# A change to a kernel

A Trainium2 kernel in Tile. Each change is traced through the code before it is run; then its result is given, and at the end why.

## The inputs

From the reference program:

~~~python
D_MODEL = 1024
BATCH = 1
SEQ = 512
DEPTH = 1
CTX_LEN = 256
GRID_W = 64
S5_WIDTH = 512
S5_GROUP = 16
S5_GROUPS = S5_WIDTH // S5_GROUP
S5_STATE = 64
S5_STEP_MIN = 1e-3
S5_STEP_MAX = 1e-1
N_DIR = 2
CONV_WIDTH = 512
CONV_K = 31
N_BRANCHES = 2
OFF_CONV = S5_WIDTH
OFF_GATE = S5_WIDTH + 2 * CONV_WIDTH
IN_COLS = OFF_GATE + N_BRANCHES * D_MODEL
N_GROUPS = 4
EXPERTS_PER_GROUP = 8
N_EXPERTS = N_GROUPS * EXPERTS_PER_GROUP
TOP_K = 2
D_EXPERT = D_MODEL // 4
N_MOD = 6
NORM_EPS = 1e-6
kernel_name = 'hybrid_s5_conformer_hmoe_dit'
~~~

## The kernel

This version passes the check below. Parts that the changes do not touch are left out, as marked.

~~~python
import math
from contextlib import ExitStack
import concourse.bass as bass
import concourse.tile as tile
from concourse import mybir
from concourse._compat import with_exitstack
from concourse.masks import make_identity
F32 = mybir.dt.float32
F32R = mybir.dt.float32r
BF16 = mybir.dt.bfloat16
I32 = mybir.dt.int32
AF = mybir.ActivationFunctionType
# ... lines 13 to 29 left out
):
    nc = tc.nc
    V, S, G, T, SY = nc.vector, nc.scalar, nc.gpsimd, nc.tensor, nc.sync
    D = 1024
    L, LC = 512, 256
    NL = L + LC
    KD = D // 128
    NG, PS5, CH = 32, 64, 16
    TC = 8
    NCH = 128
    GB = 4
# ... lines 41 to 45 left out
        if dbg is not None and name in dbg:
            SY.dma_start(out=dbg[name], in_=ap)
    const = ctx.enter_context(tc.tile_pool(name="const", bufs=1))
    dram = ctx.enter_context(tc.tile_pool(name="dram", bufs=1, space=DRAM))
    wp = ctx.enter_context(tc.tile_pool(name="wp", bufs=3))
    modp = ctx.enter_context(tc.tile_pool(name="modp", bufs=1))
# ... lines 52 to 61 left out
    def ps_mm(name, p=128):
        return ps.tile([p, 512], F32, tag="mm", name=name, bufs=4)
    def ps_s5(name, p=128):
        return ps.tile([p, 512], F32, tag="s5", name=name, bufs=2)
    def ps_tp(name, p=128):
        return ps.tile([p, 512], F32, tag="tp", name=name, bufs=2)
    def wpair(q, shape, name):
        if q % 4 == 3:
            return [wp.tile([128] + shape, F32R, tag="wx", name=name + t, bufs=2) for t in ("_h", "_l")]
        return [wp.tile([128] + shape, F32R, tag=t, name=name + t, bufs=3) for t in ("wh", "wl")]
    def wraw(name):
        return wp.tile([128, 2048], F32, tag="wr", name=name, bufs=2)
# ... lines 74 to 76 left out
        V.tensor_tensor(o, a, b, op=op)
# ... lines 78 to 81 left out
    ident = const.tile([128, 128], F32, name="ident")
# ... lines 83 to 93 left out
    SY.dma_start(out=cr[0:8], in_=c[0].rearrange("(k p) -> k p", p=128))
    SY.dma_start(out=cr[8:16], in_=c_ctx.rearrange("(k p) -> k p", p=128))
# ... lines 96 to 100 left out
    s5m = s5stack.enter_context(tc.tile_pool(name="s5m", bufs=1, side="right"))
    par = s5stack.enter_context(tc.tile_pool(name="par", bufs=2, side="right"))
# ... lines 103 to 105 left out
        S.dma_start(out=stp[64 * d:64 * d + 64, :], in_=s5_log_step[0, d:d + 1, :].to_broadcast([64, 32]))
    for i, src in enumerate((s5_lam_re, s5_lam_im)):
        S.dma_start(out=lam_n[:, i, :].rearrange("g (d p) -> g d p", d=2), in_=src[0].rearrange("d g p -> g d p"))
    for nm, src, n in (("b_ada", b_ada[0][0:2048], 16), ("g_mix", g_mix[0], 8), ("conv_b", conv_b[0], 4),
                       ("ln_g", conv_ln_g[0], 4), ("ln_b", conv_ln_b[0], 4)):
# ... lines 111 to 127 left out
        SY.dma_start(out=xt[:, 2 * h:2 * h + 2], in_=x[0, 256 * h:256 * h + 256].rearrange("(i p) d -> p i d", p=128))
    wur = []
    def load_wu(i):
        raw = modp.tile([128, KD, 256], F32, tag=("ch", "cl")[i], name="wur")
        SY.dma_start(out=raw, in_=w_in[0][:, 256 * i:256 * i + 256].rearrange("(k p) n -> p k n", p=128))
# ... lines 133 to 139 left out
        SY.dma_start(out=ctok[i], in_=ctx_in[0, 128 * i:128 * i + 128])
    load_wu(1)
    braws, craws = [], []
    for i, (bs, cs_) in enumerate(((s5_b_re, s5_c_re), (s5_b_im, s5_c_im))):
        braw = s5m.tile([64, 1024], F32, tag=("ys", "braw")[i], name="braw", bufs=1)
        SY.dma_start(out=braw, in_=bs[0].rearrange("d g p c -> (d g) (p c)"))
# ... lines 146 to 155 left out
        SY.dma_start(out=dcol[32 * g:32 * g + CH], in_=s5_d[0].rearrange("(b g c) -> g c b", c=CH, g=GB)[g])
# ... lines 157 to 179 left out
        V.tensor_reduce(out=sel32.unsqueeze(2), in_=ident.rearrange("p (c s) -> p s c", c=4), axis=mybir.AxisListType.X, op=ALU.add)
# ... lines 181 to 196 left out
            junk = wp.tile([128, 1024], F32, tag="wh", name="junk", bufs=3)
# ... lines 198 to 215 left out
    def ada_mod(j, n, mrow, ps_=ps_s5):
# ... lines 217 to 221 left out
        if j > 7:
            hs = slice(j - 8, j - 8 + n)
# ... lines 224 to 255 left out
        S.activation(rho8, h1, AF.Exp, scale=8.0)
        V.tensor_tensor(th, lam[:, 1, :], stp, op=ALU.mult)
        V.tensor_scalar(kk, th, 1.0 / TWO_PI, MAGIC, op0=ALU.mult, op1=ALU.add)
        V.tensor_scalar(kk, kk, MAGIC, None, op0=ALU.subtract)
# ... lines 260 to 263 left out
        S.activation(h1, th, AF.Sin, scale=0.5)
        V.tensor_scalar(fr, th, 8.0 / TWO_PI, None, op0=ALU.mult)
        V.tensor_scalar(kk, fr, MAGIC, MAGIC, op0=ALU.add, op1=ALU.subtract)
        V.tensor_tensor(fr, fr, kk, op=ALU.subtract)
        V.tensor_copy(frh, fr)
        V.tensor_tensor(frl, fr, frh.bitcast(F32), op=ALU.subtract)
        V.tensor_tensor(h1, h1, h1, op=ALU.mult)
# ... lines 271 to 281 left out
    def s5_turn():
        for h in range(2):
            hs = slice(16 * h, 16 * h + 16)
# ... lines 285 to 307 left out
        V.tensor_tensor(den, den, t1, op=ALU.add)
# ... lines 309 to 330 left out
        T.matmul(acc, lhsT=wh, rhs=ah, start=start, stop=False)
        T.matmul(acc, lhsT=wh, rhs=al, start=False, stop=False)
        T.matmul(acc, lhsT=wl, rhs=ah, start=False, stop=stop)
    def split(hi, lo, raw):
        S.activation(hi, raw, AF.Copy)
        V.tensor_tensor(lo, raw, hi.bitcast(F32), op=ALU.subtract)
    def wunit(raw, name, q=0):
        hi, lo = wpair(q, list(raw.shape[1:]), name)
# ... lines 339 to 342 left out
        SY.dma_start(out=raw, in_=w[:, c0:c0 + n].rearrange("(k p) n -> p k n", p=128))
# ... lines 344 to 361 left out
    with tc.manual_schedule(engines={mybir.EngineType.PE, mybir.EngineType.Activation, mybir.EngineType.DVE, mybir.EngineType.Pool}):
# ... lines 363 to 382 left out
    ch_ = modp.tile([128, KD, LC], F32R, tag="ch", name="ch_h")
    cl_ = modp.tile([128, KD, LC], F32R, tag="cl", name="ch_l")
    par_r, vbs = {}, {}
    def s5_vb(b):
        gs = slice(GB * b, GB * b + GB)
# ... lines 388 to 397 left out
    def s5_pa(b):
        gs = slice(GB * b, GB * b + GB)
# ... lines 400 to 405 left out
        V.tensor_scalar(tb2, sin, MAGIC, MAGIC, op0=ALU.add, op1=ALU.subtract)
        V.tensor_tensor(sin, sin, tb2, op=ALU.subtract)
        r["cos"], r["sin"] = cos, sin
        cl = [par.tile([128, GB, 9, CH], F32, tag=f"cl{i}", name=f"cl{i}") for i in range(2)]
# ... lines 410 to 422 left out
    def s5_bd(b):
        gs = slice(GB * b, GB * b + GB)
# ... lines 425 to 428 left out
        S.activation(cos, sin, AF.Sin, scale=math.pi)
        S.activation(sin, sin, AF.Sin, scale=2 * PI_IN)
        S.activation(cos, cos, AF.Square)
        c1, c2, cb = -2.0, 1.0, ones[:, 0:1]
        V.tensor_scalar(cos, cos, c1, c2, op0=ALU.mult, op1=ALU.add)
# ... lines 434 to 444 left out
    def s5_pk(b):
        r = par_r[b]
        cl = r["cl"]
# ... lines 448 to 453 left out
        ks = par.tile([128, 16, CH], F32, tag="ks", name="ks", bufs=1)
# ... lines 455 to 459 left out
        SY.dma_start(out=kd[b], in_=ks[:, 0:15])
        m = par.tile([128, GB, 128], F32, tag="m", name="m")
        for g in range(GB):
            src = bass.AP(kd.tensor, kd.offset + (128 * b + 32 * g) * 15 * CH, [[15 * CH, CH], [CH, TC], [1, TC * CH]])
# ... lines 464 to 472 left out
        S.activation(hf, pl_, AF.Identity, scale=gsc[:, k, 0:1], bias=mod[:, k, 0:1])
# ... lines 474 to 483 left out
    def ux_part(k, j):
        wh, wl = (a[:, k, :] for a in wu[j])
        mm3(pu[j], wh, wl, hh[:, k, :], hl[:, k, :], k == 0, k == KD - 1)
    def uc_part(k, j):
        wh, wl = (a[:, k, :] for a in wu[j])
        pcx = puc[j // 2][:, j % 2, :]
        T.matmul(pcx, lhsT=wh, rhs=ch_[:, k, :], start=(k == 0 and j % 2 == 0), stop=False, skip_group_check=True)
        T.matmul(pcx, lhsT=wh, rhs=cl_[:, k, :], start=False, stop=False, skip_group_check=True)
        T.matmul(pcx, lhsT=wl, rhs=ch_[:, k, :], start=False, stop=(k == KD - 1), skip_group_check=True)
# ... lines 493 to 496 left out
        S.dma_start(out=ybuf.rearrange("(p a) d -> p a d", p=64)[:, 4 * j:4 * j + 4], in_=zero.unsqueeze(1).to_broadcast([64, 4, D]))
    MANM = {mybir.EngineType.PE, mybir.EngineType.Activation}
    with tc.manual_schedule(engines=MANM):
# ... lines 500 to 539 left out
        SY.dma_start(out=ud[j], in_=ub)
# ... lines 541 to 546 left out
    def s5_in(b):
# ... lines 548 to 550 left out
        for i in range(2):
            for g in range(GB):
                for d in range(2):
                    T.matmul(pv[i][64 * d:64 * d + 64, g, :], lhsT=r["vt"][i][:, g, 64 * d:64 * d + 64], rhs=ut[:, g, ::1 - 2 * d], start=True, stop=True, skip_group_check=True)
# ... lines 555 to 561 left out
        ett('V')(a3, a3, a4, ALU.subtract)
# ... lines 563 to 567 left out
        for i, src in enumerate((a1, a3)):
            V.tensor_tensor_scan(so[i], rhf, src, 0.0, op0=ALU.mult, op1=ALU.add)
        st = [s5m.tile([128, GB, 64], F32, tag="sst", name=f"st{i}", bufs=4) for i in range(2)]
# ... lines 571 to 573 left out
        V.tensor_tensor(b1, sv[0], co, op=ALU.mult)
        V.tensor_tensor(b2, sv[1], si, op=ALU.mult)
        V.tensor_tensor(b3_, sv[0], si, op=ALU.mult)
        V.tensor_tensor(b4, sv[1], co, op=ALU.mult)
        for d in range(2):
            h = slice(64 * d, 64 * d + 64)
            ett('V')(st[0][h, :, ::1 - 2 * d], b1[h], b2[h], ALU.subtract)
            ett('G')(st[1][h, :, ::1 - 2 * d], b3_[h], b4[h], ALU.add)
        return ut, st
    def s5_read(b, ut, st):
        r = par_r.pop(b)
        pyt = ps_mm("py").rearrange("p (g n) -> p g n", g=GB)
        py = [pyt[64 * (g % 2):64 * (g % 2) + 64, g // 2, :] for g in range(GB)]
        for g2 in range(0, GB, 2):
            for i in range(2):
                for g in (g2, g2 + 1):
                    T.matmul(py[g], lhsT=st[i][:, g, :], rhs=r["cl"][i][:, g, 0:8, :].rearrange("p q h -> p (q h)"),
                             start=(i == 0), stop=False, skip_group_check=True)
            for g in (g2, g2 + 1):
                T.matmul(py[g], lhsT=ut[:, g, 32:96], rhs=r["m"][:, g, :], start=False, stop=True, skip_group_check=True)
        if b % 2 == 0:
            ysb.append(s5m.tile([64, TC, 128], F32, tag="ys", name="ys", bufs=1))
# ... lines 596 to 600 left out
    def s5_out(j):
        pt = ps_tp("pt")
        for t in range(TC):
            T.transpose(pt[:, 64 * t:64 * t + 64], ysb[j][:, t, :], ident[0:64, 0:64])
        y = sm.tile([128, L], F32, tag="yt", name="yt", bufs=1)
        S.activation(y.rearrange("p (c t) -> p c t", t=TC), pt.rearrange("p (t c) -> p c t", t=TC), AF.Copy)
        S.activation(yh[:, j, :], y, AF.Copy)
        V.tensor_tensor(yl[:, j, :], y, yh.bitcast(F32)[:, j, :], op=ALU.subtract)
    vp = [modp.tile([128, 2, ROWS, PADW], F32, tag=t, name=f"vp{t}") for t in ("ch", "cl")]
# ... lines 610 to 622 left out
    def z_split(t):
        if t < len(zt):
            c0, i, _ = zt[t]
            raw = zraw[c0][:, :, 128 * i:128 * i + 128]
            zu[t] = wpair(0, list(raw.shape[1:]), "zu")
            S.activation(zu[t][0], raw, AF.Copy)
            (G if t in ZPOOL else V).tensor_tensor(zu[t][1], raw, zu[t][0].bitcast(F32), op=ALU.subtract)
    def z_tile(t):
# ... lines 631 to 634 left out
        acc = ps_mm("zp")
        for k in range(KD):
            mm3(acc, w[0][:, k, :], w[1][:, k, :], hh[:, k, :], hl[:, k, :], k == 0, k == KD - 1)
        if kind == "a":
            zp.append(acc)
            return
        sg = t2k("sg")
        S.activation(sg, acc, AF.Sigmoid)
        if kind == "b":
            jb = t // 4
            V.scalar_tensor_tensor(vp[jb][:, i, :, HALF:HALF + RW], sg.rearrange("p (r t) -> p r t", r=ROWS), 0.0,
                                   zp.pop().rearrange("p (r t) -> p r t", r=ROWS), op0=ALU.add, op1=ALU.mult)
            conv_taps(2 * jb + i)
        else:
            SY.dma_start(out=gd[2 * kind + i], in_=sg)
# ... lines 650 to 654 left out
    def conv_taps(j):
        src = vp[j // 2][:, j % 2]
        dst = cacc[j // 2][:, j % 2, :].rearrange("p (r t) -> p r t", r=ROWS)
        e = V
        taps.append(lambda: e.tensor_scalar(dst, src[:, :, 0:RW], cwt[:, j, 0:1], col("conv_b", j), op0=ALU.mult, op1=ALU.add))
        for k in range(1, TAPS):
            taps.append(lambda k=k: e.scalar_tensor_tensor(dst, src[:, :, k:k + RW], cwt[:, j, k:k + 1], dst, op0=ALU.mult, op1=ALU.add))
# ... lines 662 to 666 left out
    def ada_load(m):
        if m < 32:
            n, q = divmod(m, 4)
            araw[m] = wp.tile([128, 2, 512], F32, tag="wx", name="wa3", bufs=2)
            SY.dma_start(out=araw[m], in_=w_ada[0][256 * q:256 * q + 256, 2048 + 512 * n:2560 + 512 * n].rearrange("(k p) n -> p k n", p=128))
    def ada_step(m):
# ... lines 673 to 677 left out
        if n in ADA_PE:
            pm = ps_tp("pma")
# ... lines 680 to 689 left out
        for i in range(2):
            k = 2 * q + i
            S.activation(raw[:, i], raw[:, i], AF.Copy, scale=condz[:, k, 8:9])
# ... lines 693 to 695 left out
    def ada_sum(n):
# ... lines 697 to 701 left out
        SY.dma_start(out=bg, in_=rows2(b_ada[0, 2048 + 512 * n:2560 + 512 * n]))
        pr = ps_tp("padr")
        T.matmul(pr[0:np_, 0:w], lhsT=lh, rhs=a[:, 0:w], start=True, stop=True)
        V.tensor_tensor(bg, pr[0:np_, 0:w], bg, op=ALU.add)
        if n in (4, 5):
            gf = t2k("adg", p=np_)[:, 0:w]
            SY.dma_start(out=gf, in_=rows2(g_ffn[0, 512 * (n - 4):512 * (n - 4) + 512]))
            V.scalar_tensor_tensor(bg, bg, 1.0, gf, op0=ALU.add, op1=ALU.mult)
        SY.dma_start(out=rows2(adr[n]), in_=bg)
    def gate_load(ct):
        t = t2k("gl")
        SY.dma_start(out=t, in_=gd[ct])
        return t
    at = [0]
    def ada(n):
        for _ in range(n):
            if at[0] % 4 == 2 and 2 < at[0] <= 32 + 2:
                ada_sum((at[0] - 2) // 4 - 1)
            if at[0] < 32:
                ada_step(at[0])
            at[0] += 1
# ... lines 723 to 729 left out
    with tc.manual_schedule(engines=MANM):
# ... lines 731 to 739 left out
        MID = {"R": lambda b: s5_read(b, *inp.pop(b)), "U": lambda b: s5_ut(b + 2), "P": lambda b: if_(s5_pa, b + 2), "a": lambda b: ada(1),
               "A": lambda b: zt_(3 * b + 3), "B": lambda b: zt_(3 * b + 4), "C": lambda b: zt_(3 * b + 5),
               "O": lambda b: s5_out(b // 2) if b % 2 else None, "D": lambda b: if_(s5_bd, b + 2), "b": lambda b: if_(s5_pv, b + 2),
# ... lines 743 to 760 left out
    e1 = ctx.enter_context(tc.tile_pool(name="e1", bufs=3, reuse_waits="tile"))
    NE, NGR = 32, 4
    NLG = 8 + NE
    NT = L // 128
    U32 = mybir.dt.uint32
    mz = ctx.enter_context(tc.tile_pool(name="mz", bufs=1, reuse_waits="tile"))
    wr_t = mz.tile([128, KD, NLG], F32, name="wr_t")
    G.memset(wr_t, 0.0)
    SY.dma_start(out=wr_t[:, :, 0:4], in_=w_route_group[0].rearrange("(k p) n -> p k n", p=128))
    SY.dma_start(out=wr_t[:, :, 8:NLG], in_=w_route_expert[0].rearrange("(k p) n -> p k n", p=128))
    br_t = mz.tile([128, NLG], F32, name="br_t")
    G.memset(br_t, -3.0e38)
    SY.dma_start(out=br_t[:, 0:4], in_=b_route_group[0:1, :].to_broadcast([128, 4]))
    SY.dma_start(out=br_t[:, 8:NLG], in_=b_route_expert[0:1, :].to_broadcast([128, 32]))
# ... lines 775 to 786 left out
    h2d = dram.tile([L, D], F32, name="h2d")
    x1d = dram.tile([L, D], F32, name="x1d")
# ... lines 789 to 793 left out
    ex = mz.tile([128, NT, 2], F32, name="ex")
    rk = mz.tile([128, NT, 2], F32, name="rk")
    ab = mz.tile([128, NT, 3, NE], BF16, name="ab")
    oh = mz.tile([128, NT, 2, 128], BF16, name="oh")
    rv = mz.tile([128, NT, 2, 2, NE], BF16, name="rv")
    e3 = ctx.enter_context(tc.tile_pool(name="e3", bufs=4, reuse_waits="tile"))
# ... lines 800 to 807 stand in the diff
        if j < 7:
# ... lines 809 to 834 stand in the diff
    post = poststack.enter_context(tc.tile_pool(name="post", bufs=1, side="right", reuse_waits="tile"))
    pmu = ps_tp("pmu")
    for j in range(4):
        T.matmul(pmu, lhsT=ones, rhs=cacc[j // 2][:, j % 2], start=(j == 0), stop=(j == 3))
    mu = t2k("mu")
    S.activation(mu, pmu, AF.Copy, scale=1.0 / 512.0)
    pvr = ps_tp("pvr")
    for j in range(4):
        cj = cacc[j // 2][:, j % 2]
        V.tensor_tensor(cj, cj, mu, op=ALU.subtract)
        sq = t2k("sq")
        S.activation(sq, cj, AF.Square)
        T.matmul(pvr, lhsT=ones, rhs=sq, start=(j == 0), stop=(j == 3))
    rs = t2k("rs")
    S.activation(rs, pvr, AF.Sqrt, bias=eps, scale=1.0 / 512.0)
    V.reciprocal(rs, rs)
    for j in range(4):
        cj = cacc[j // 2][:, j % 2]
        V.tensor_tensor(cj, cj, rs, op=ALU.mult)
        S.activation(cj, cj, AF.Silu, scale=col("ln_g", j), bias=col("ln_b", j))
    mh = post.tile([128, 8, L], F32R, tag="mh", name="mh")
    ml = post.tile([128, 8, L], F32R, tag="ml", name="ml")
    for jb in range(2):
        raw = wraw("wglu").rearrange("p (a k n) -> p a k n", a=2, k=4)
        for a in range(2):
            SY.dma_start(out=raw[:, a], in_=w_glu[0][:, 512 * a + 256 * jb:512 * a + 256 * jb + 256].rearrange("(k p) n -> p k n", p=128))
        u = [wunit(raw[:, a], f"glu{a}") for a in range(2)]
        for i in range(2):
            ada(1)
            pq = []
            for a in range(2):
                p_ = ps_mm("pglu")
                for k in range(4):
                    mm3(p_, u[a][0][:, k, 128 * i:128 * i + 128], u[a][1][:, k, 128 * i:128 * i + 128], yh[:, k, :], yl[:, k, :], k == 0, k == 3)
                pq.append(p_)
            sg = t2k("sgl")
            one, hf_ = 1.0, 0.5
            S.activation(sg, pq[1], AF.Tanh, scale=0.5)
            V.scalar_tensor_tensor(sg, sg, one, pq[0], op0=ALU.add, op1=ALU.mult)
            S.activation(gl_[0][:, 2 * jb + i, :], sg, AF.Copy, scale=hf_)
            V.scalar_tensor_tensor(gl_[1][:, 2 * jb + i, :], sg, hf_, gl_[0].bitcast(F32)[:, 2 * jb + i, :], op0=ALU.mult, op1=ALU.subtract)
    cy = xp.tile([128, 2, 4, L], F32R, tag="x16", name="cy")
    for j in range(4):
        cj = cacc[j // 2][:, j % 2]
        S.activation(cy[:, 0, j, :], cj, AF.Copy)
        V.tensor_tensor(cy[:, 1, j, :], cj, cy.bitcast(F32)[:, 0, j, :], op=ALU.subtract)
    acc = [modp.tile([128, 2048], F32, tag=t, name=f"acc_{t}") for t in ("ch", "cl")]
    def mod_load(h, r):
        SY.dma_start(out=acc[h][:, 1024 * r:1024 * r + 1024], in_=adr[4 * h + 2 * r:4 * h + 2 * r + 2].rearrange("(o n) d -> o (n d)", o=1).to_broadcast([128, 1024]))
# ... lines 884 to 886 left out
    for jb in range(2):
        ua, ub_ = [], []
        raws = [wload(nm, w[0], 512 * jb, k=4, n=512) for nm, w in (("wao", w_a_out), ("wbo", w_b_out))]
        for q in range(2):
            for raw, lst in zip(raws, (ua, ub_)):
                lst.append(wunit(raw[:, :, 256 * q:256 * q + 256], f"wab{q}"))
        for i in range(4):
# ... lines 894 to 896 left out
            for u, ah, al in ((ua, gl_[0], gl_[1]), (ub_, cy[:, 0], cy[:, 1])):
                p_ = ps_mm("pab")
                w_h, w_l = u[i // 2]
                c0 = 128 * (i % 2)
                for k in range(4):
                    mm3(p_, w_h[:, k, c0:c0 + 128], w_l[:, k, c0:c0 + 128], ah[:, k, :], al[:, k, :], k == 0, k == 3)
                pq.append(p_)
# ... lines 904 to 908 left out
            S.activation(mh[:, ct, :], m1, AF.Copy, scale=hf_)
            V.scalar_tensor_tensor(ml[:, ct, :], m1, hf_, mh.bitcast(F32)[:, ct, :], op0=ALU.mult, op1=ALU.subtract)
    ada(35 - at[0])
    for h, r in ((0, 1), (1, 0)):
        mod_load(h, r)
    def logits(plog, src, hf):
        ph = ps_tp("ph")
        for k in range(4):
            T.transpose(ph[:, 128 * k:128 * k + 128], src[:, 128 * k:128 * k + 128], ident)
        ht = t2k("ht")
        S.activation(ht, ph, AF.Copy)
        for k in range(4):
            T.matmul(plog[:, 0:NLG], lhsT=ht[:, 128 * k:128 * k + 128], rhs=wr_t[:, 4 * hf + k, :], start=(hf == 0 and k == 0), stop=(hf == 1 and k == 3))
    def route_const():
        plog = ps_s5("plog")
# ... lines 924 to 927 left out
    def route_half(i, hf):
        if hf == 0:
            xgt[i] = t4k("xgt")
            plogs[i] = ps_s5("plog")
        cs_ = slice(512 * hf, 512 * hf + 512)
        (V if hf else G).tensor_tensor(xgt[i][:, cs_], xr[:, i, cs_], g2[:, cs_], op=ALU.mult)
        logits(plogs[i], xgt[i][:, cs_], hf)
    def route(i):
        rsi = rs2[:, i:i + 1]
        V.tensor_tensor(rsi, ss2[:, i, 0:1], ss2[:, i, 1:2], op=ALU.add)
        S.activation(rsi, rsi, AF.Sqrt, bias=eps, scale=1.0 / D)
        V.reciprocal(rsi, rsi)
        h2 = xgt[i]
        V.scalar_tensor_tensor(h2, h2, rsi, sh2, op0=ALU.mult, op1=ALU.add)
# ... lines 942 to 946 left out
        V.max(out=mxs[:, i, 0], in_=lg[:, 0:8])
        V.max_index(out=mi[:, 0:8], in_max=mxs[:, i, 0], in_values=lg[:, 0:8])
# ... lines 949 to 953 left out
        V.max(out=mxs[:, i, 1], in_=mlg)
        V.max_index(out=mi[:, 8:16], in_max=mxs[:, i, 1], in_values=mlg)
        V.tensor_copy(ex[:, i, :], mi[:, 8:10])
        a2 = ab[:, i, 0:2, :]
        V.tensor_tensor(a2, io128[:, 0:NE].unsqueeze(1).to_broadcast([128, 2, NE]), ex[:, i, :].unsqueeze(2).to_broadcast([128, 2, NE]), op=ALU.is_equal)
        V.tensor_tensor(ab[:, i, 2, :], ab[:, i, 0, :], ab[:, i, 1, :], op=ALU.add)
        prk = ps_tp("prk")
        for j in range(i + 1):
            T.matmul(prk[:, 0:NE], lhsT=(onesb if j < i else tri), rhs=ab[:, j, 2, :], start=(j == 0), stop=(j == i))
        for a in range(2):
            V.tensor_tensor(rv[:, i, :, a, :], a2, pos[:, i, :, a].unsqueeze(2).to_broadcast([128, 2, NE]), op=ALU.mult)
        rt = sc_[:, 40:104].rearrange("p (q e) -> p q e", q=2)
        V.tensor_tensor(rt, a2, prk[:, 0:NE].unsqueeze(1).to_broadcast([128, 2, NE]), op=ALU.mult)
        V.tensor_reduce(out=rk[:, i, :].unsqueeze(2), in_=rt, axis=mybir.AxisListType.X, op=ALU.add)
        V.tensor_tensor(oh[:, i], io128.unsqueeze(1).to_broadcast([128, 2, 128]), rk[:, i, :].unsqueeze(2).to_broadcast([128, 2, 128]), op=ALU.is_equal)
    xr = xp.tile([128, 4, D], F32, tag="x16", name="xr")
    SY.dma_start(out=xr, in_=x[0].rearrange("(i p) d -> p i d", p=128))
    for hf in range(2):
        if hf == 1:
            for m in range(5, 7):
                load_p(m)
        uo = []
        for q in range(2):
            raw = wraw("wo").rearrange("p (k n) -> p k n", k=4)
            SY.dma_start(out=raw, in_=w_o[0][512 * q:512 * q + 512, 512 * hf:512 * hf + 512].rearrange("(k p) n -> p k n", p=128))
            for r_ in range(2):
                uo.append(wunit(raw[:, 2 * r_:2 * r_ + 2, :], f"wo{r_}", 2 * q + r_))
        def wo_mm(po, i, k):
            w_h, w_l = uo[k // 2]
            ts_ = slice(128 * i, 128 * i + 128)
            T.matmul(po, lhsT=mh[:, k, ts_], rhs=w_h[:, k % 2, :], start=(k == 0), stop=False)
            T.matmul(po, lhsT=ml[:, k, ts_], rhs=w_h[:, k % 2, :], start=False, stop=False)
            T.matmul(po, lhsT=mh[:, k, ts_], rhs=w_l[:, k % 2, :], start=False, stop=(k == KD - 1))
# ... lines 987 to 992 left out
        if hf == 0:
            pos_ = [ps_mm("po") for i in range(4)]
            for k in range(KD):
# ... lines 996 to 1000 left out
        else:
            for i in range(4):
                route_half(i, 0)
                po = ps_mm("po")
                for k in range(KD):
                    wo_mm(po, i, k)
                wo_out(po, i)
                G.dma_start(out=x1d[128 * i:128 * i + 128], in_=xr[:, i, :])
                route_half(i, 1)
                if i > 0:
                    route(i - 1)
            route(3)
    poststack.close()
# ... lines 1014 to 1020 stand in the diff
    SY.dma_start(out=gt2, in_=adr[6:8].rearrange("(o n) d -> o (n d)", o=1).to_broadcast([128, D]))
    xgs = [mo.tile([128, D], F32, name=f"xg{j}", tag=f"xg{j}", bufs=1) for j in range(NXG)]
    for a_ in xgs:
        G.memset(a_, 0.0)
    pw = mz2.tile([128, NT, 2], F32, name="pw")
    def weights():
        d = mz2.tile([128, NT, 8], F32, name="wd")
        V.tensor_tensor(d[:, :, 0:4], lgs[:, :, 0:4], mxs[:, :, 0, 0:1].to_broadcast([128, NT, 4]), op=ALU.subtract)
        V.tensor_tensor(d[:, :, 4:5], mxs[:, :, 1, 1:2], mxs[:, :, 1, 0:1], op=ALU.subtract)
        S.activation(d[:, :, 0:5], d[:, :, 0:5], AF.Exp)
        V.tensor_reduce(out=d[:, :, 5:6], in_=d[:, :, 0:4], axis=mybir.AxisListType.X, op=ALU.add)
# ... lines 1032 to 1035 left out
    def indices(pt, p, n, name):
        em = mz2.tile([128, 2, n], F32, tag="ixe", name=name + "_e", bufs=1)[0:p]
        t = mz2.tile([128, 2, n], F32, tag="ixs", name=name + "_s", bufs=1)[0:p]
        V.tensor_copy(t, pt)
# ... lines 1040 to 1047 left out
    pt = ps_tp("ptab")
    n = 0
    for i in range(NT):
        for q in range(2):
            T.matmul(pt[:, 0:2 * NE], lhsT=oh[:, i, q, :], rhs=rv[:, i, q].rearrange("p a e -> p (a e)"), start=(n == 0), stop=(n == 2 * NT - 1))
            n += 1
    ix = indices(pt[:, 0:2 * NE].rearrange("p (a e) -> p a e", a=2), 128, NE, "tb")
    pcnt = ps_s5("pcnt")
    for i in range(NT):
        T.matmul(pcnt[0:1, 0:NE], lhsT=onesb[:, 0:1], rhs=ab[:, i, 2, :], start=(i == 0), stop=(i == NT - 1))
    cnt = mz2.tile([1, 5, NE], F32, name="cnt")
    V.tensor_copy(cnt[:, 0], pcnt[0:1, 0:NE])
    SIZES = (16, 32, 48, 64, 96, 128)
    size = mz2.tile([1, NE], I32, name="size")
    V.tensor_scalar(cnt[:, 1], cnt[:, 0], float(SIZES[0]), None, op0=ALU.is_gt)
    for n_ in SIZES[1:-1]:
        V.scalar_tensor_tensor(cnt[:, 1] if n_ < SIZES[-2] else size, cnt[:, 0], float(n_), cnt[:, 1], op0=ALU.is_gt, op1=ALU.add)
    V.tensor_scalar(cnt[:, 2], cnt[:, 0], 128.0, None, op0=ALU.is_gt)
    for b in range(2, NT):
        V.scalar_tensor_tensor(cnt[:, 2], cnt[:, 0], 128.0 * b, cnt[:, 2], op0=ALU.is_gt, op1=ALU.add)
    V.tensor_tensor_scan(cnt[:, 3], onesf1, cnt[:, 2], 0.0, op0=ALU.mult, op1=ALU.add)
# ... lines 1069 to 1101 stand in the diff
    def scatter(idx, y):
        return G.indirect_dma_start(out=ybuf, out_offset=bass.IndirectOffsetOnAxis(ap=idx, axis=0), in_=y, in_offset=None,
                             bounds_check=2 * L - 1, oob_is_err=False)
# ... lines 1105 to 1148 stand in the diff
    more = {}
    def by_size(e, f, lo=0, hi=len(SIZES)):
        if hi - lo == 1:
            return [f(SIZES[lo])]
        mid = (lo + hi) // 2
        with tc.If(more[e] > mid - 1) as big:
            r = by_size(e, f, mid, hi)
        with big.Else():
            r += by_size(e, f, lo, mid)
        return r
    def gather_e(e):
        if e < NE:
            more[e] = nc.values_load(size[0:1, e:e + 1], engines=[EN.Pool], min_val=0, max_val=len(SIZES) - 1, skip_runtime_bounds_check_because=BYC)
            by_size(e, lambda n: gather(xgs[e % NXG][0:n], ix[0:n, 0, e:e + 1]))
    scattered = []
    def scatter_e(e, y):
        ins = by_size(e, lambda n: scatter(ix[0:n, 1, e:e + 1], y[0:n]))
        for i_ in ins:
            for p_ in scattered:
                tc.declare_no_dep(i_.ins if hasattr(i_, "ins") else i_, p_.ins if hasattr(p_, "ins") else p_, reason="rows of different experts")
        scattered.extend(ins)
# ... lines 1170 to 1173 left out
    n_gen = nc.values_load(ngen[0:1, 0:1], min_val=0, max_val=4, skip_runtime_bounds_check_because=BYC)
    with tc.If(n_gen > 0):
        with tc.For_i(0, n_gen, 1):
            row = mz2.tile([1, 3, NE], F32, name="grow")
# ... lines 1178 to 1180 left out
            V.tensor_tensor(row[:, 1], row[:, 0], io128[0:1, 0:NE], op=ALU.mult)
# ... lines 1182 to 1187 left out
            pbb = ps_tp("pbb")
# ... lines 1189 to 1191 left out
            pt = ps_tp("ptg")
            n = 0
            for i in range(NT):
                for q in range(2):
                    g8 = mz2.tile([128, 8], F32, tag="g8", name="g8", bufs=2)
                    V.tensor_scalar(g8[:, 0:1], ex[:, i, q:q + 1], eb[:, 0:1], None, op0=ALU.is_equal)
                    V.tensor_tensor(g8[:, 1:2], rk[:, i, q:q + 1], eb[:, 1:2], op=ALU.subtract)
                    og = mz2.tile([128, 128], BF16, tag="og", name="og", bufs=2)
                    V.tensor_scalar(og, io128, g8[:, 1:2], None, op0=ALU.is_equal)
                    rg = mz2.tile([128, 2], BF16, tag="rg", name="rg", bufs=2)
                    V.tensor_scalar(rg, pos[:, i, q, :], g8[:, 0:1], None, op0=ALU.mult)
                    T.matmul(pt[:, 0:2], lhsT=og, rhs=rg, start=(n == 0), stop=(n == 2 * NT - 1))
                    n += 1
            ixg = indices(pt[:, 0:2].unsqueeze(2), 128, 1, "tg")
# ... lines 1206 to 1212 stand in the diff
                        SY.dma_start(out=v[:, :, a, :], in_=ws[a][256 * q:256 * q + 256].rearrange("(k p) n -> p k n", p=128))
                else:
                    SY.dma_start(out=t, in_=ws[2][128 * (q - 4):128 * (q - 4) + 128])
                return t
# ... lines 1217 to 1223 stand in the diff
                    T.transpose(pt[:, 128 * k:128 * k + 128], xg[:, 512 * h + 128 * k:512 * h + 128 * k + 128], ident)
                S.activation(xt_[:, 512 * h:512 * h + 512], pt, AF.Copy)
            pgg = ps_mm("peg")
            for q in range(4):
# ... lines 1228 to 1244 stand in the diff
        for h in range(2):
            t = eraw("x1").rearrange("p (i d) -> p i d", i=2)
            SY.dma_start(out=t, in_=x1d[256 * h:256 * h + 256].rearrange("(i p) d -> p i d", p=128))
            x1s.append(t)
        x1s.append(eraw("gfin")[:, 0:1024])
        SY.dma_start(out=x1s[2], in_=g_final.rearrange("(o d) -> o d", o=1).to_broadcast([128, D]))
    DIRECT = (NE - 2, NE - 1)
    last = {}
    sel = mz2.tile([128, 2, 2, NT, 2], F32, name="sel")
    def last_weights():
        for j, e in enumerate(DIRECT):
            V.tensor_scalar(sel[:, j, 0], ex, float(e), None, op0=ALU.is_equal)
            V.tensor_tensor(sel[:, j, 1], sel[:, j, 0], pw, op=ALU.mult)
            V.tensor_tensor(sel[:, j, 1, :, 0], sel[:, j, 1, :, 0], sel[:, j, 1, :, 1], op=ALU.add)
    def last_prepare(j):
        g, t = (xgs[j][:, 512 * k:512 * k + 512].rearrange("p (i s) -> p i s", i=NT) for k in range(2))
        gtt(g, oh[:, :, 0, :], sel[:, j, 0, :, 0:1].to_broadcast([128, NT, 128]), ALU.mult)
        gtt(t, oh[:, :, 1, :], sel[:, j, 0, :, 1:2].to_broadcast([128, NT, 128]), ALU.mult)
# ... lines 1263 to 1269 stand in the diff
            T.transpose(pt[:, 128 * i:128 * i + 128], xgs[j][:, 128 * i:128 * i + 128], ident)
        S.activation(last["oh"][:, 512 * j:512 * j + 512], pt, AF.Copy)
        pg = ps_tp("pgs")
        for i in range(NT):
# ... lines 1274 to 1284 stand in the diff
            V.tensor_tensor(parts[1][:, hs], y[:, hs], parts[0].bitcast(F32)[:, hs], op=ALU.subtract)
        last[j] = parts
    ssf = mz2.tile([128, 2, NT], F32, name="ssf")
    yrs, xis = [], []
    def last_rows():
        for i in range(NT):
            t = eraw("yr").rearrange("p (q d) -> p q d", q=2)
            yb = bass.AP(ybuf.tensor, ybuf.offset + 128 * i * D, [[D, 128], [L * D, 2], [1, D]])
            ld = SY.dma_start(out=t, in_=yb)
            for p_ in scattered:
                tc.add_manual_dep(ld.ins if hasattr(ld, "ins") else ld, (p_.ins if hasattr(p_, "ins") else p_).name, mybir.DependencyInfo(mybir.DependencyClass.Sync, mybir.DependencyReason.DATA), reason="results of every expert")
            yrs.append(t)
            xis.append(x1s[i // 2][:, i % 2])
    def last_add0(i):
        S.activation(yrs[i][:, 0], yrs[i][:, 0], AF.Copy, scale=pw[:, i, 0:1])
    def last_add1(i):
        y = yrs[i][:, 0]
        V.scalar_tensor_tensor(y, yrs[i][:, 1], pw[:, i, 1:2], y, op0=ALU.mult, op1=ALU.add)
        if i < 2:
            gtt(y, y, gt2, ALU.mult)
            gtt(xis[i], xis[i], y, ALU.add)
        else:
            V.tensor_tensor(y, y, gt2, op=ALU.mult)
            V.tensor_tensor(xis[i], xis[i], y, op=ALU.add)
    def last_out(i):
        for h in range(2):
            hs = slice(512 * h, 512 * h + 512)
            pf = ps_mm("pf")
            for j in range(2):
                for r_ in range(2):
                    T.matmul(pf, lhsT=last["oh"][:, 512 * j + 128 * i:512 * j + 128 * i + 128], rhs=last[j][r_][:, hs], start=(j + r_ == 0), stop=(j + r_ == 2))
            V.tensor_tensor(xis[i][:, hs], xis[i][:, hs], pf, op=ALU.add)
        S.activation(yrs[i][:, 0], xis[i], AF.Square, accum_out=ssf[:, 0, i:i + 1])
        S.activation(ssf[:, 1, i:i + 1], ssf[:, 0, i:i + 1], AF.Sqrt, bias=eps, scale=1.0 / D)
    def last_norm(i):
        xi = xis[i]
        V.reciprocal(ssf[:, 1, i:i + 1], ssf[:, 1, i:i + 1])
        if i < 2:
            S.activation(xi, xi, AF.Copy, scale=ssf[:, 1, i:i + 1])
            gtt(xi, xi, x1s[2], ALU.mult)
        else:
# ... lines 1326 to 1380 stand in the diff
                last_y(pd, 0)
            if e == NE:
                S.activation(rs2, rs2, AF.Sqrt)
                for i in range(4):
                    last_add0(i)
# ... lines 1386 to 1401 stand in the diff
                last_rows()
        for i in range(NT):
            if i > 1:
                last_add1(i)
            last_out(i)
            if i > 0:
                last_norm(i - 1)
        last_norm(NT - 1)
_INS = ['x', 'c', 'ctx', 'c_ctx', 'w_ada', 'b_ada', 'g_mix', 'g_ffn', 'w_in',
# ... lines 1411 to 1413 left out
        'w_exp_gate', 'w_exp_up', 'w_exp_down', 'g_final']
_OUTS = [((1, 512, 1024), 'float32')]
def kernel(**inputs):
# ... lines 1417 to 1423 left out
    for name in _INS:
        a = _np.ascontiguousarray(inputs[name])
        arrays[f"in_{name}_dram"] = a
        args.append(nc.dram_tensor(f"in_{name}_dram", a.shape, _mybir.dt.from_np(a.dtype), kind="ExternalInput").ap())
    for i, (shape, dtype) in enumerate(_OUTS):
        dt = _mybir.dt.from_np(_np.dtype(dtype))
        args.append(nc.dram_tensor(f"out_{i}_dram", shape, dt, kind="ExternalOutput").ap())
# ... lines 1431 to 1435 left out
~~~

## The check

Each version is built for the chip and then run in the instruction-level simulator with its race detector on. The run must end, and the outputs must be finite and agree with the reference within bounds. A version can fail by a data race, a semaphore race, a deadlock, NaN or inf, wrong values, a read of memory that it has not written, or a refusal by the build. The simulator fills memory that was never written with NaN and refuses most reads of bytes that still belong to an earlier tile. Tile gives a tile its slot at its first write; tiles of one tag take their slots in the order in which the code first writes them, while other ready work may be reordered; a deadlock over slots is found when the kernel is built.

## Change 1, to the kernel above

~~~diff
--- before.py
+++ after.py
@@ -800,8 +800,12 @@
     gl_ = [e3.tile([128, 4, L], F32R, tag="er", name=f"gl{i}") for i in range(2)]
     erc = [0]
     er2 = {}
+    NER = 20
+    PIECES = range(9, 13)
     def eraw(name):
-        j = erc[0] % 13
+        while erc[0] % NER in PIECES:
+            erc[0] += 1
+        j = erc[0] % NER
         erc[0] += 1
         if j < 3:
             return e1.tile([128, 2048], F32, tag="er", name=name)
@@ -809,26 +813,31 @@
             return e3.tile([128, 2048], F32, tag="er", name=name)
         if j < 9:
             return wraw(name)
-        if j < 11:
-            return modp.tile([128, 2048], F32, tag=("ch", "cl")[j - 9], name=name)
-        if j == 11:
+        if j < 15:
+            return modp.tile([128, 2048], F32, tag=("ch", "cl")[j - 13], name=name)
+        if j == 15:
             er2[0] = xp.tile([128, 4096], F32, tag="x16", name=name)
-        return er2[0][:, 2048 * (j - 11):2048 * (j - 11) + 2048]
-    def part_load(gate, up, down, h, q=SY):
+        if j < 17:
+            return er2[0][:, 2048 * (j - 15):2048 * (j - 15) + 2048]
+        return mo_[0].tile([128, 2048], F32, tag="er", name=name, bufs=3)
+    mo_ = []
+    def part_load(src, q=SY):
+        src = src.rearrange("(p k) n -> p (k n)", p=128)
+        j = erc[0] % NER
+        if j in PIECES:
+            erc[0] += 1
+            t = [wp.tile([128, 1024], F32, tag=g, name="eraw", bufs=3 if j < 12 else 2) for g in (("wh", "wl") if j < 12 else ("wx", "wx"))]
+            for i in range(2):
+                q.dma_start(out=t[i], in_=src[:, 1024 * i:1024 * i + 1024])
+            return t
         t = eraw("eraw")
-        if h < 2:
-            t = t.rearrange("p (a k n) -> p a k n", a=2, k=4)
-            for a, src in enumerate((gate, up)):
-                q.dma_start(out=t[:, a], in_=src[512 * h:512 * h + 512].rearrange("(p k) n -> p k n", k=4))
-        else:
-            t = t.rearrange("p (k n) -> p k n", k=2)
-            q.dma_start(out=t, in_=down.rearrange("(p k) n -> p k n", k=2))
-        return t
+        q.dma_start(out=t, in_=src)
+        return [t[:, 0:1024], t[:, 1024:2048]]
     eraws = {}
     def load_p(m, *a):
         if m < 3 * 32:
             e = m // 3
-            eraws.setdefault(e, []).append(part_load(w_exp_gate[0, e], w_exp_up[0, e], w_exp_down[0, e], m % 3, *a))
+            eraws.setdefault(e, []).append(part_load((w_exp_gate, w_exp_up, w_exp_down)[m % 3][0, e], *a))
     for m in range(5):
         load_p(m)
     poststack = ExitStack()
@@ -1014,7 +1023,8 @@
     smstack.close()
     mo = ctx.enter_context(tc.tile_pool(name="mo", bufs=2, side="right", reuse_waits="tile"))
     mz2 = ctx.enter_context(tc.tile_pool(name="mz2", bufs=1, side="right", reuse_waits="tile"))
-    for m in range(7, 9):
+    mo_.append(mo)
+    for m in range(7, 13):
         load_p(m)
     NXG = 2
     gt2 = mo.tile([128, D], F32, name="gt2", tag="gt2", bufs=1)
@@ -1069,33 +1079,6 @@
     ngen = mz2.tile([1, 1], I32, name="ngen")
     V.tensor_copy(ngen, cnt[:, 3, NE - 1:NE])
     V.tensor_tensor(cnt[:, 4], cnt[:, 3], cnt[:, 2], op=ALU.subtract)
-    def gu_views(r, q, u):
-        src = r[q // 2][:, :, 2 * (q % 2):2 * (q % 2) + 2, :].rearrange("p a k n -> p k a n")
-        return [t.rearrange("p k (a n) -> p k a n", a=2) for t in u] + [src]
-    def unit_hi(r, q):
-        u = wpair(q, [2, 512], "ew")
-        hi, lo, src = gu_views(r, q, u)
-        S.activation(hi, src, AF.Copy)
-        return u
-    def unit_lo(r, q, u, keep=False):
-        hi, lo, src = gu_views(r, q, u)
-        i = V.tensor_tensor(lo, src, hi.bitcast(F32), op=ALU.subtract)
-        if keep:
-            tc.keep_in_program_order(i)
-        return u
-    def unit_gu(r, q):
-        return unit_lo(r, q, unit_hi(r, q))
-    def unit_d_hi(r, q):
-        u = [mo.tile([128, 1024], F32R, tag=t, name="e" + t, bufs=2) for t in ("dh", "dl")]
-        S.activation(u[0], r[2][:, q, :], AF.Copy)
-        return u
-    def unit_d_lo(r, q, u, keep=False):
-        i = V.tensor_tensor(u[1], r[2][:, q, :], u[0].bitcast(F32), op=ALU.subtract)
-        if keep:
-            tc.keep_in_program_order(i)
-        return u
-    def unit_d(r, q):
-        return unit_d_lo(r, q, unit_d_hi(r, q))
     def gather(xg, idx):
         G.indirect_dma_start(out=xg, out_offset=None, in_=h2d, in_offset=bass.IndirectOffsetOnAxis(ap=idx, axis=0),
                              bounds_check=L - 1, oob_is_err=False)
@@ -1105,44 +1088,43 @@
     def tile_x(xg, st, h):
         pt = ps_tp("pxt").rearrange("p (k s) -> p k s", k=4)
         for k in range(4):
-            T.transpose(pt[:, k, :], xg[:, 512 * h + k:512 * h + 512:4], ident)
-        sh_ = st[:, 4 * h:4 * h + 4]
-        S.activation(sh_[:, :, 0, :], pt, AF.Copy)
-        V.tensor_tensor(sh_[:, :, 1, :], pt, sh_.bitcast(F32)[:, :, 0, :], op=ALU.subtract)
+            T.transpose(pt[:, k, :], xg[:, 4 * h + k:D:8], ident)
+        if h:
+            V.tensor_copy(st[:, 4:8], pt)
+        else:
+            S.activation(st[:, 0:4], pt, AF.Copy)
     def new_st():
-        return mo.tile([128, KD, 2, 128], F32R, tag="st", name="st")
-    def tile_gu(pg, st, unit, q):
-        w_h, w_l = unit
-        for k2 in range(2):
-            k = 2 * q + k2
-            T.matmul(pg, lhsT=st[:, k, 0, :], rhs=w_h[:, k2, :], start=(k == 0), stop=False)
-            T.matmul(pg, lhsT=st[:, k, 1, :], rhs=w_h[:, k2, :], start=False, stop=False)
-            T.matmul(pg, lhsT=st[:, k, 0, :], rhs=w_l[:, k2, :], start=False, stop=(k == KD - 1))
+        return mo.tile([128, KD, 128], F32, tag="st", name="st")
+    HP = (slice(0, 64), slice(64, 128))
+    def tile_gu(pg, st, r, a, ks):
+        for k in ks:
+            cs_ = slice(256 * (k % 4), 256 * (k % 4) + 256)
+            for w in range(2):
+                T.matmul(pg[a][HP[a if w else 1 - a], 0:256], lhsT=st[:, k, HP[a]], rhs=r[w][k // 4][:, cs_], start=(k == 0), stop=(k == KD - 1), skip_group_check=True)
     def tile_act(pg):
-        sg = mo.tile([128, 256], F32, tag="sge", name="sge", bufs=1)
-        S.activation(sg, pg[:, 0:256], AF.Silu)
-        V.tensor_tensor(sg, pg[:, 256:512], sg, op=ALU.mult)
+        sg = mo.tile([128, 256], F32, tag="sge", name="sge", bufs=2)
+        for a in range(2):
+            S.activation(sg[HP[a]], pg[a][HP[1 - a], 0:256], AF.Silu)
+            V.tensor_tensor(sg[HP[a]], pg[a][HP[a], 0:256], sg[HP[a]], op=ALU.mult)
         return sg
     def tile_at(sg):
-        pa = ps_s5("pat")[:, 0:256].rearrange("p (k s) -> p k s", k=2)
+        pa = ps_tp("pat")[:, 0:256].rearrange("p (k s) -> p k s", k=2)
         for k in range(2):
             T.transpose(pa[:, k, :], sg[:, k:256:2], ident)
-        at = mo.tile([128, 2, 2, 128], F32R, tag="at", name="at", bufs=1)
-        S.activation(at[:, :, 0, :], pa, AF.Copy)
-        V.tensor_tensor(at[:, :, 1, :], pa, at.bitcast(F32)[:, :, 0, :], op=ALU.subtract)
+        at = mo.tile([128, 2, 128], F32, tag="at", name="at", bufs=1)
+        S.activation(at, pa, AF.Copy)
         return at
-    def tile_down(pd, at, unit, k):
-        w_h, w_l = unit
-        hs = [slice(512 * h, 512 * h + 512) for h in range(2)]
-        for h in range(2):
-            T.matmul(pd[h], lhsT=at[:, k, 0, :], rhs=w_h[:, hs[h]], start=(k == 0), stop=False)
-            T.matmul(pd[h], lhsT=at[:, k, 0, :], rhs=w_l[:, hs[h]], start=False, stop=False)
-        for h in range(2):
-            T.matmul(pd[h], lhsT=at[:, k, 1, :], rhs=w_h[:, hs[h]], start=False, stop=(k == 1))
+    def tile_down(pd, at, r, a):
+        for k in range(2):
+            for h in range(2):
+                T.matmul(pd[a][HP[1 - a if h else a]], lhsT=at[:, k, HP[a]], rhs=r[2][k][:, 512 * h:512 * h + 512], start=(k == 0), stop=(k == 1), skip_group_check=True)
+    def new_y():
+        return mo.tile([128, D], F32, tag="ye", name="ye", bufs=3)
     def tile_y(pd):
-        y = mo.tile([128, D], F32, tag="ye", name="ye", bufs=3)
-        for h in range(2):
-            S.activation(y[:, 512 * h:512 * h + 512], pd[h], AF.Copy)
+        y = new_y()
+        for a in range(2):
+            V.tensor_copy(y[HP[a], 0:512], pd[a][HP[a]])
+            S.activation(y[HP[a], 512:1024], pd[a][HP[1 - a]], AF.Copy)
         return y
     EN = mybir.EngineType
     BYC = "a count of tokens"
@@ -1206,7 +1188,7 @@
             er = nc.values_load(eid[0:1, 0:1], engines=[EN.SP], min_val=0, max_val=NE - 1, skip_runtime_bounds_check_because=BYC)
             ws = [w[0, bass.ds(er, 1)].rearrange("e d n -> (e d) n") for w in (w_exp_gate, w_exp_up, w_exp_down)]
             def w_part(q):
-                t = mo.tile([128, 1024], F32R, tag=("dh", "dl")[q % 2], name="gw", bufs=2).bitcast(F32)
+                t = wp.tile([128, 1024], F32, tag=("wh", "wl")[q % 2], name="gw", bufs=3)
                 if q < 4:
                     v = t.rearrange("p (k a n) -> p k a n", k=2, a=2)
                     for a in range(2):
@@ -1217,7 +1199,7 @@
             xg = mo.tile([128, D], F32, tag="ye", name="xgg", bufs=3)
             G.memset(xg, 0.0)
             gather(xg, ixg[:, 0])
-            xt_ = new_st().bitcast(F32).rearrange("p k a s -> p (k a s)")
+            xt_ = new_st().rearrange("p k s -> p (k s)")
             for h in range(2):
                 pt = ps_tp("pxt")
                 for k in range(4):
@@ -1228,17 +1210,23 @@
                 t = w_part(q)
                 for k in range(2 * q, 2 * q + 2):
                     T.matmul(pgg, lhsT=xt_[:, 128 * k:128 * k + 128], rhs=t[:, 512 * (k % 2):512 * (k % 2) + 512], start=(k == 0), stop=(k == KD - 1))
-            sg = tile_act(pgg)
+            sg = mo.tile([128, 256], F32, tag="sge", name="sge", bufs=2)
+            S.activation(sg, pgg[:, 0:256], AF.Silu)
+            V.tensor_tensor(sg, pgg[:, 256:512], sg, op=ALU.mult)
             pa = ps_s5("pat")
             for k in range(2):
                 T.transpose(pa[:, 128 * k:128 * k + 128], sg[:, 128 * k:128 * k + 128], ident)
-            S.activation(xt_[:, 1024:1280], pa[:, 0:256], AF.Copy)
+            at_ = mo.tile([128, 256], F32, tag="at", name="atg", bufs=1)
+            S.activation(at_, pa[:, 0:256], AF.Copy)
             pd = [ps_mm("ped0"), ps_mm("ped1")]
             for k in range(2):
                 t = w_part(4 + k)
                 for h in range(2):
-                    T.matmul(pd[h], lhsT=xt_[:, 1024 + 128 * k:1152 + 128 * k], rhs=t[:, 512 * h:512 * h + 512], start=(k == 0), stop=(k == 1))
-            scattered.append(scatter(ixg[:, 1], tile_y(pd)))
+                    T.matmul(pd[h], lhsT=at_[:, 128 * k:128 * k + 128], rhs=t[:, 512 * h:512 * h + 512], start=(k == 0), stop=(k == 1))
+            yg = new_y()
+            for h in range(2):
+                S.activation(yg[:, 512 * h:512 * h + 512], pd[h], AF.Copy)
+            scattered.append(scatter(ixg[:, 1], yg))
             V.tensor_scalar(itr[:, 0:1], itr[:, 0:1], 1.0, None, op0=ALU.add)
     x1s = []
     def last_loads():
@@ -1263,7 +1251,7 @@
         gtt(g, g, t, ALU.add)
     def last_turn(j):
         if j == 0:
-            last["oh"] = new_st().rearrange("p k a s -> p (k a s)")
+            last["oh"] = mo.tile([128, 1024], F32R, tag="st", name="loh")
             last["gs"] = mz2.tile([128, 2], F32, name="gs")
         pt = ps_tp("pht")
         for i in range(NT):
@@ -1274,11 +1262,14 @@
             T.matmul(pg[:, 0:1], lhsT=xgs[j][:, 128 * i:128 * i + 128], rhs=sel[:, j, 1, i, 0:1], start=(i == 0), stop=(i == NT - 1))
         V.tensor_copy(last["gs"][:, j:j + 1], pg[:, 0:1])
     def last_y(pd, j):
-        y = mo.tile([128, D], F32, tag="ye", name="ye", bufs=3)
+        y = new_y()
         parts = wpair(0, [D], "yp")
+        for a in range(2):
+            S.activation(y[HP[a], 512:1024], pd[a][HP[1 - a]], AF.Copy)
         for h in range(2):
             hs = slice(512 * h, 512 * h + 512)
-            V.scalar_tensor_tensor(y[:, hs], pd[h], last["gs"][:, j:j + 1], gt2[:, hs], op0=ALU.mult, op1=ALU.mult)
+            for a in range(2):
+                V.scalar_tensor_tensor(y[HP[a], hs], y[HP[a], hs] if h else pd[a][HP[a]], last["gs"][HP[a], j:j + 1], gt2[HP[a], hs], op0=ALU.mult, op1=ALU.mult)
             S.activation(parts[0][:, hs], y[:, hs], AF.Copy)
         for h in range(2):
             hs = slice(512 * h, 512 * h + 512)
@@ -1326,55 +1317,51 @@
             V.scalar_tensor_tensor(xi, xi, ssf[:, 1, i:i + 1], x1s[2], op0=ALU.mult, op1=ALU.mult)
         SY.dma_start(out=out[0, 128 * i:128 * i + 128], in_=xi)
     MAN = {EN.PE, EN.Activation, EN.DVE}
-    ug, ud_, st, pgs = {}, {}, {}, {}
+    st, pgs, wide = {}, {}, {}
+    def load_wide(e):
+        if e < NE - 2:
+            wide[e] = nc.values_load(size[0:1, e:e + 1], engines=[EN.PE], min_val=0, max_val=len(SIZES) - 1, skip_runtime_bounds_check_because=BYC)
+    def second(e, f):
+        if e < NE - 2:
+            with tc.If(wide[e] > SIZES.index(64)):
+                f()
+        else:
+            f()
     with tc.manual_schedule(engines=MAN):
+        load_wide(0)
         st[0] = new_st()
-        ug[0] = [unit_gu(eraws[0], q) for q in range(1)]
-        early = [unit_hi(eraws[0], q) for q in range(1, 4)]
-        ud_[0] = [unit_d_hi(eraws[0], q) for q in range(2)]
-        for q, u in enumerate(early, 1):
-            ug[0].append(unit_lo(eraws[0], q, u))
-        for q in range(2):
-            unit_d_lo(eraws[0], q, ud_[0][q])
         for h in range(2):
             tile_x(xgs[0], st[0], h)
-        for m in range(9, 13):
+        for m in range(13, 17):
             load_p(m, S)
+        for m in range(17, 19):
+            load_p(m)
         for e in range(NE + 1):
-            for m in range(3 * e + 13, 3 * e + 16):
-                load_p(m)
             gather_e(e + NXG)
             if e == NE - 3:
                 last_loads()
             if e > 0:
                 sg = tile_act(pgs.pop(e - 1))
             if e < NE:
-                if e > 0:
-                    ug[e].append(unit_gu(eraws[e], 3))
-                pgs[e] = ps_mm("peg")
-                for q in range(2):
-                    tile_gu(pgs[e], st[e], ug[e][q], q)
-            if e + 1 < NE:
-                u0 = unit_hi(eraws[e + 1], 0)
-                st[e + 1] = new_st()
+                pgs[e] = (ps_mm("peg"), ps_s5("pegb"))
+                tile_gu(pgs[e], st[e], eraws[e], 0, range(4))
+            load_wide(e + 1)
             if e > 0:
                 at = tile_at(sg)
+            if e < NE:
+                tile_gu(pgs[e], st[e], eraws[e], 0, range(4, 8))
             if e + 1 < NE:
-                ug[e + 1] = [unit_lo(eraws[e + 1], 0, u0)]
+                st[e + 1] = new_st()
                 for h in range(2):
                     tile_x(xgs[(e + 1) % NXG], st[e + 1], h)
-                ug[e + 1].append(unit_gu(eraws[e + 1], 1))
+            if e < NE:
+                second(e, lambda: tile_gu(pgs[e], st[e], eraws[e], 1, range(8)))
             if e > 0:
-                pd = [ps_mm("ped0"), ps_mm("ped1")]
-                tile_down(pd, at, ud_[e - 1][0], 0)
-            if 0 < e < NE:
-                ud_[e] = [unit_d(eraws[e], 0)]
-            if e > 0:
-                tile_down(pd, at, ud_[e - 1][1], 1)
-            if 0 < e < NE:
-                ud_[e].append(unit_d(eraws[e], 1))
+                pd = (ps_mm("ped"), ps_s5("pedb"))
+                tile_down(pd, at, eraws[e - 1], 0)
+                second(e - 1, lambda: tile_down(pd, at, eraws[e - 1], 1))
             if 0 < e < NE - 1:
-                y = tile_y(pd)
+                scatter_e(e - 1, tile_y(pd))
             if e == NE - 1:
                 for j in range(2):
                     last_turn(j)
@@ -1386,16 +1373,11 @@
                 last_add1(0)
                 last_add1(1)
                 last_y(pd, 1)
-            if e < NE:
-                for q in range(2, 4):
-                    tile_gu(pgs[e], st[e], ug[e][q], q)
-            if e + 1 < NE:
-                ug[e + 1].append(unit_gu(eraws[e + 1], 2))
+            for m in range(3 * e + 19, 3 * e + 22):
+                load_p(m)
             if e == 1:
                 weights()
                 last_weights()
-            if 0 < e < NE - 1:
-                scatter_e(e - 1, y)
             if e >= NE - 3 and e < NE - 1:
                 last_prepare(e - NE + 3)
             if e == NE - 2:
~~~

### Trace

1. The hunks, in order.
- `eraw`: the rotation grows from 13 to `NER = 20`. Slots 9 to 12 (`PIECES`) become pairs of [128,1024] tiles in tags wh/wl/wx, and slots 17 to 19 use a new tag "er" in `mo` with bufs=3.
- `part_load`: one whole matrix per load, viewed `(p k) n -> p (k n)`, returned as two halves of 1024.
- Preloads after `mo` opens: m = 7..12.
- The `unit_*` hi/lo splits and tags dh, dl are removed.
- `tile_x`, `new_st`, `tile_gu`, `tile_act`, `tile_at`, `tile_down`, `tile_y`: plain fp32 matmuls on 64-token halves, PSUM pairs (mm, s5). `pat` moves to tag tp.
- General loop: `w_part` moves to wh/wl, with its own `sg`, `at_`, `yg`.
- `last["oh"]` stays in tag st. `last_y` works by halves.
- Main loop: `wide[e]` on PE, and `second` puts half a=1 under `tc.If`.

2. Slot sequence. m=0..8 take j=0..8 (e1, e3, wraw). m=9..11 take wh+wl, m=12 takes both wx, m=13,14 ch/cl, m=15,16 x16, m=17..19 `mo`. Each of the 20 positions matches its tag's bufs.
Loads up to m=18 precede the loop, and trip e loads 3e+19..3e+21 at its end. Load m reuses the slot of m-20, that is 3e-1, 3e, 3e+1. Part 3e-1 is the down matrix of e-1, read by `tile_down` in trip e. Parts 3e and 3e+1 are gate and up of e, read by `tile_gu` in trip e. Outside the x16 pair, all readers are written before the load, so no cycle forms there.

3. Does the general loop starve on wh/wl? It stands after `range(7, 13)`, when m=9..11 (expert 3) hold all three wh and wl slots until trip 4 of the main loop. `w_part` inside `tc.If(n_gen > 0)` asks for `wp.tile(... tag=("wh", "wl")[q % 2], bufs=3)`, three of each.
Tiles of one tag are first written in code order, so m=9,10,11 take the three wh slots first. Their release needs `tile_gu`/`tile_down` of expert 3, written after the `If` block.
The block is scheduled as a unit, and those readers likely cannot move ahead of it. In the old code `w_part` used dh/dl, first used elsewhere only afterwards.

4. Checking step 3 against the counter. The `range(5)` loads, then `range(5, 7)` at `hf == 1`, then `range(7, 13)` give erc = m throughout, since no other `eraw` call comes earlier in the printed code. `j in PIECES` holds for m=9..12, and `j < 12` selects ("wh","wl") for 9, 10, 11. The hunk at line 1023 precedes the general loop at about 1174.
The first `gw` (q=0, tag wh) is the fourth wh tile with three live. It has no slot until expert 3's gate is released in trip 3. The wl tag is in the same state for q=1.
The dependency closes into a cycle if the main loop needs the block to finish. Instructions outside the block, main-loop matmuls included, cannot interleave with it. The only escape is to schedule the whole block after trip 4.

5. Can the block slide later? Tag order ties it. In tag st (bufs=2), `xt_` is first written in the block, ahead of `st[0]`. In tags mm, tp, sge, at and ye the block's tiles also come first in code order. So `st[0]` cannot be written before `xt_`, and trip 3 needs st[0..3].
The other escape is to delay loads m=9..11 past the block, but tag order puts them before `gw`. The chain is: `gw` waits for release of m=9; that waits for `tile_gu` of expert 3; that waits for `st[3]`, after `xt_`, inside the block that holds `gw`. This is a slot cycle, present at build time whatever `n_gen` is at run time.
Lines 1170 to 1187 are partly left out, and the printed lines show no release of these tiles.

6. Did the passing code have the like? Its preloads before the block were m=0..8 in e1, e3 and wr, none a tag the block allocates from. The new overlap comes wholly from pairing `range(7, 13)` with `w_part` on wh/wl.

7. Index mapping. For gate, row d = 8p+k lands at columns 256k, so k//4 picks the half and `256 * (k % 4)` the columns. `xg[:, 4 * h + k:D:8]` transposes d = 8p+(4h+k) into `st[:, 4h+k]`, which agrees. For down, row 2p+k is `r[2][k]`, and `sg[:, k:256:2]` matches it.

8. PSUM halves. For a=0, gate (w=0) goes to `HP[1]` and up to `HP[0]`. `tile_act` reads Silu from `HP[1 - a]` and the multiplier from `HP[a]`. In `tile_down`, h=0 goes to `HP[a]` and h=1 to `HP[1-a]`, as `tile_y` reads them. The Trainium skill, "PSUM — Partial Sum Buffer", states that groups in different quadrants of one bank are independent, so both `start=(k == 0)` groups hold.

9. The skipped half. With at most 64 tokens `wide` is at most 3, `SIZES.index(64)` = 3, and `tile_gu(..., 1, ...)` does not run. `tile_act` still reads `pg[1]`, the `pegb` tile, unconditionally. Those bytes were never written under that tile on such a path. With 1024 assignments over 32 experts the mean is 32, so expert 0 probably skips. This would be a read of another tile's bytes at trip 1, and `tile_y` repeats it on `pedb`. It arises only at run time.

10. The tail. `last_loads` at e=29 starts at erc=96 (j=16, half of the live x16 tile), then 17, 18. `last_rows` takes j=19, 0, 1, 2. `wpair(0, [D], "yp")` takes wh/wl, whose last holders m=89..91 (experts 29, 30): m=89 is released after trip 30, so `last_y(pd, 0)` finds a slot. One point stands out: j=16 at erc=96 reuses `er2[0]`, whose first half holds m=95; the halves are disjoint.

11. Space. `mo` gains 24 KiB of "er" and 1 KiB of sge, and loses 16 KiB of dh/dl, 8 KiB of st and 1 KiB of at: a net of zero.

12. Weighing. The slot cycle of steps 3 to 5 lies in tag order and should surface when the kernel is built, ahead of any run. The unwritten read of `pegb` in step 9 ranks second and would show only if the build got through. The forecast is a deadlock over the wh/wl slots at `gw`.

Verdict before the run: it deadlocks (chance of passing: 14 in 100).

### Result

The version deadlocked.

~~~text
DeadlockException: Deadlock detected!
Tile eraw_4792 (needed by I-4793, InstDMACopy from kernel.py::834) is waiting for a slot of tag 'er' of pool 'e1' (bufs=3); all of that tag's slots are held by eraw_3266, eraw_3268, eraw_3270.
Tile eraw_4924 (needed by I-4925, InstDMACopy from kernel.py::834) is waiting for a slot of tag 'er' of pool 'e3' (bufs=4); all of that tag's slots are held by eraw_3272, eraw_3274, eraw_4023, eraw_4025.
Tile eraw_5072 (needed by I-5073, InstDMACopy from kernel.py::834) is waiting for a slot of tag 'wr' of pool 'wp' (bufs=2); all of that tag's slots are held by eraw_4385, eraw_4387.
Tile eraw_5340 (needed by I-5342, InstDMACopy from kernel.py::831) is waiting for a slot of tag 'wx' of pool 'wp' (bufs=2); all of that tag's slots are held by eraw_4401, eraw_4402.
Tile gw_4637 (needed by I-4512, BassTileConditionalBlock from kernel.py::1157) is waiting for a slot of tag 'wh' of pool 'wp' (bufs=3); all of that tag's slots are held by eraw_4389, eraw_4393, eraw_4397.
Tile eraw_5603 (needed by I-5604, InstDMACopy from kernel.py::834) is waiting for a slot of tag 'er' of pool 'mo' (bufs=3); all of that tag's slots are held by eraw_4709, eraw_4711, eraw_4790.
If the tiles on a line above must be live at the same time, raise bufs= for their tag or give some of them another tag.
  line 1413, in kernel: with _tile.TileContext(nc) as tc:
~~~

## Why change 1 failed

Another version passed the same check. Against the failing version:

~~~diff
--- before.py
+++ after.py
@@ -1188,7 +1188,7 @@
             er = nc.values_load(eid[0:1, 0:1], engines=[EN.SP], min_val=0, max_val=NE - 1, skip_runtime_bounds_check_because=BYC)
             ws = [w[0, bass.ds(er, 1)].rearrange("e d n -> (e d) n") for w in (w_exp_gate, w_exp_up, w_exp_down)]
             def w_part(q):
-                t = wp.tile([128, 1024], F32, tag=("wh", "wl")[q % 2], name="gw", bufs=3)
+                t = mo.tile([128, 2048], F32, tag="er", name="gw", bufs=3)[:, 0:1024]
                 if q < 4:
                     v = t.rearrange("p (k a n) -> p k a n", k=2, a=2)
                     for a in range(2):
@@ -1327,7 +1327,10 @@
                 f()
         else:
             f()
+    half_b = [ps_s5(n_) for n_ in ("pegb", "pedb")]
     with tc.manual_schedule(engines=MAN):
+        for t in half_b:
+            V.memset(t, 0.0)
         load_wide(0)
         st[0] = new_st()
         for h in range(2):
@@ -1343,7 +1346,7 @@
             if e > 0:
                 sg = tile_act(pgs.pop(e - 1))
             if e < NE:
-                pgs[e] = (ps_mm("peg"), ps_s5("pegb"))
+                pgs[e] = (ps_mm("peg"), half_b[0])
                 tile_gu(pgs[e], st[e], eraws[e], 0, range(4))
             load_wide(e + 1)
             if e > 0:
@@ -1357,7 +1360,7 @@
             if e < NE:
                 second(e, lambda: tile_gu(pgs[e], st[e], eraws[e], 1, range(8)))
             if e > 0:
-                pd = (ps_mm("ped"), ps_s5("pedb"))
+                pd = (ps_mm("ped"), half_b[1])
                 tile_down(pd, at, eraws[e - 1], 0)
                 second(e - 1, lambda: tile_down(pd, at, eraws[e - 1], 1))
             if 0 < e < NE - 1:
~~~

The deciding line of the message says `gw_4637`, needed by the conditional block I-4512, waits for tag 'wh', held by eraw_4389, eraw_4393 and eraw_4397.

`range(7, 13)` now runs before `tc.If(n_gen > 0)`. Loads m=9, 10, 11 have `j in PIECES` and `j < 12`, so each takes one wh and one wl slot, three of three. They hold expert 3's gate, up and down, last read in trips 3, 3 and 4.

Inside the block, `w_part` asks for `tag=("wh", "wl")[q % 2]`, a fourth wh tile. The rule is Tile's slot order: tiles of one tag are first written in code order, and a slot returns after its last reader. Trip 3 needs `st[3]`, which follows the block's `xt_` in tag st, so the block and the main loop wait on each other. The other five lines are likely later `eraw` loads stalled behind that cycle.

The passing kernel kept `gw` in dh/dl, which had no earlier holder, and preloaded only m=0..8.

The repair puts `gw` in `mo`'s tag "er", whose first `eraw` is m=17, written after the block. All three slots are free for the six `gw` tiles to rotate through. That removes the cycle; it is a cure.

On a chip. The build stops while the instructions are being ordered, so no program exists and nothing reaches a chip.

The trace in hindsight. Steps 3 to 5 decided it; the message names `gw` and 'wh'.

Step 10 holds: m=89..91 are last read in trip 30, before `last_y(pd, 0)` in trip 31, and the tail's `eraw` calls use j=16..19 and 0..2. Step 3 is wrong in one detail, "hold all three wh and wl slots until trip 4": m=9 and m=10 are last read in trip 3, and only m=11 is held until trip 4. The cycle stands either way. Step 2's match of positions to bufs is not shown for x16, whose pool is left out.

Step 5 rested partly on left-out lines of the block. Step 9's second fault, reading `pegb` and `pedb` after a skipped `second`, was not run here. The passing version lacks it: those become two fixed tiles, zeroed before the loop.

To carry over. When a change moves a tile allocated inside a `tc.If` or `For_i` block to another tag, or deepens the preloads ahead of the block, count that tag's live tiles at block entry against bufs. If all slots are held by tiles whose readers come after the block and depend on it, the build deadlocks.
